# A change to a kernel

A Trainium2 kernel in Tile. Each change is traced through the code before it is run; then its result is given, and at the end why.

## The inputs

From the reference program:

~~~python
D_MODEL = 2048
BATCH = 1
SEQ = 512
DEPTH = 1
DEC_BATCH = 8
DEC_SEQ = 1
PAST_LEN = 4096
PAGE_SIZE = 128
MIX_WIDTH = D_MODEL
DN_WIDTH = MIX_WIDTH // 2
DN_HEADS = 8
DN_HEAD_DIM = DN_WIDTH // DN_HEADS
CONV_W = 4
CHUNK = 64
POOL_WIDTH = MIX_WIDTH - DN_WIDTH
POOL_WINDOWS = (2, 4, 8, 16)
N_POOL_GROUPS = len(POOL_WINDOWS)
POOL_GROUP = POOL_WIDTH // N_POOL_GROUPS
POOL_BUF = max(POOL_WINDOWS) - 1
D_FF = -(-8 * D_MODEL // (3 * 256)) * 256
IN_COLS = 4 * DN_WIDTH + 2 * DN_HEADS + POOL_WIDTH
EPS = 1e-6
kernel_name = "hymba_gdn_pool_decoder_step"
_drawn_inputs = setup_inputs
def setup_inputs(seed: int = 0) -> dict:
    key = jax.random.key(seed)
    ks = jax.random.split(key, 20)
    f32 = jnp.float32
    def nrm(k, shape, scale):
        return jax.random.normal(k, shape, f32) * scale
    x_prompt = nrm(ks[0], (BATCH, SEQ, D_MODEL), 1.0)
    x_sample = nrm(ks[1], (DEC_BATCH, DEC_SEQ, D_MODEL), 1.0)
    state_delta = nrm(ks[2], (DEPTH, DEC_BATCH, DN_HEADS, DN_HEAD_DIM, DN_HEAD_DIM), DN_HEAD_DIM ** -0.5)
    state_conv = nrm(ks[3], (DEPTH, DEC_BATCH, CONV_W - 1, 3 * DN_WIDTH), 1.0)
    state_pool = nrm(ks[4], (DEPTH, DEC_BATCH, POOL_BUF, POOL_WIDTH), 1.0)
    norm_mix = 1.0 + nrm(ks[5], (DEPTH, D_MODEL), 0.02)
    w_in = nrm(ks[6], (DEPTH, D_MODEL, IN_COLS), D_MODEL ** -0.5)
    conv_w = nrm(ks[7], (DEPTH, CONV_W, 3 * DN_WIDTH), CONV_W ** -0.5)
    a_log = jnp.log(jax.random.uniform(ks[8], (DEPTH, DN_HEADS), f32, 1.0, 16.0))
    dt = jnp.exp(jax.random.uniform(ks[9], (DEPTH, DN_HEADS), f32, math.log(1e-3), math.log(1e-1)))
    dt_bias = dt + jnp.log(-jnp.expm1(-dt))
    dn_norm = 1.0 + nrm(ks[10], (DEPTH, DN_HEAD_DIM), 0.02)
    w_pool = nrm(ks[11], (DEPTH, N_POOL_GROUPS, POOL_GROUP, POOL_GROUP), POOL_GROUP ** -0.5)
    pool_scale = 1.0 + nrm(ks[12], (DEPTH, POOL_WIDTH), 0.1)
    w_out = nrm(ks[13], (DEPTH, MIX_WIDTH, D_MODEL), (2 * DEPTH * MIX_WIDTH) ** -0.5)
    norm_ffn = 1.0 + nrm(ks[14], (DEPTH, D_MODEL), 0.02)
    w_gate_up = nrm(ks[15], (DEPTH, D_MODEL, 2 * D_FF), D_MODEL ** -0.5)
    w_down = nrm(ks[16], (DEPTH, D_FF, D_MODEL), (2 * DEPTH * D_FF) ** -0.5)
    norm_final = 1.0 + nrm(ks[17], (D_MODEL,), 0.02)
    return {"x_prompt": x_prompt, "x_sample": x_sample,
            "state_delta": state_delta, "state_conv": state_conv, "state_pool": state_pool,
            "norm_mix": norm_mix, "w_in": w_in, "conv_w": conv_w, "a_log": a_log,
            "dt_bias": dt_bias, "dn_norm": dn_norm, "w_pool": w_pool, "pool_scale": pool_scale,
            "w_out": w_out, "norm_ffn": norm_ffn, "w_gate_up": w_gate_up, "w_down": w_down,
            "norm_final": norm_final}
def setup_inputs(seed=0):
    import zlib
    import numpy as np
    out = dict(_drawn_inputs(seed))
    spreads = {}
    factors = {'dn_norm': 8.0, 'norm_ffn': 5.457, 'norm_final': 2.816}
    for name, (base, spread) in spreads.items():
        noise = np.random.default_rng([zlib.crc32(name.encode()), seed]).standard_normal(out[name].shape)
        drawn = base * np.exp(spread * noise) if base else spread * noise
        out[name] = __import__('jax').numpy.asarray(drawn.astype(out[name].dtype))
    for name, factor in factors.items():
        out[name] = (out[name] * factor).astype(out[name].dtype)
    return out
~~~

## The kernel

This version passes the check below. Parts that the changes do not touch are left out, as marked.

~~~python
from contextlib import ExitStack
import concourse.bass as bass
import concourse.tile as tile
from concourse import mybir
from concourse._compat import with_exitstack
from concourse.masks import make_identity
F32 = mybir.dt.float32
F32R = mybir.dt.float32r
I32 = mybir.dt.int32
AF = mybir.ActivationFunctionType
ALU = mybir.AluOpType
AX = mybir.AxisListType
PSUM = bass.MemoryType.PSUM
DRAM = bass.MemoryType.DRAM
P = 128
D = 2048
KT = D // P
NB = 8
SEQ = 512
NTOK = NB + SEQ
H = 8
NCH = 4
FF = 5632
FT = FF // P
EPS = 1e-6
POOLBUF = 15
# ... lines 27 to 35 stand in the diff
    "qts": 1, "fq": 2, "aq": 1, "vs": 1, "R": 2, "W": 2, "S": 2, "so": 2, "ro": 2, "s0": 2, "s2": 1, "kd": 4, "st": 2,
}
SKEW = 3
AHEAD = 2000
class Weave:
    def __init__(self):
        self.tracks, self.wait, self.now = ([], []), [0, 0], 0
    def add(self, task, track=0, delay=0):
        self.tracks[track].append((task, self.now + delay))
    def step(self):
        self.now += 1
        for i, tasks in enumerate(self.tracks):
            self.wait[i] -= 1
            while tasks and self.wait[i] <= 0 and self.now >= tasks[0][1]:
                n = next(tasks[0][0], None)
                if n is None:
                    tasks.pop(0)
                else:
                    self.wait[i] = n
    def finish(self, track):
        while self.tracks[track]:
            self.step()
@with_exitstack
def decoder_kernel(ctx, tc, x_prompt, x_sample, state_delta, state_conv, state_pool, norm_mix, w_in,
                   conv_w, a_log, dt_bias, dn_norm, w_pool, pool_scale, w_out, norm_ffn, w_gate_up,
                   w_down, norm_final, y_prompt, y_sample, nd_prompt, nc_prompt, np_prompt,
                   nd_sample, nc_sample, np_sample):
    nc = tc.nc
    te, act, dve, pool, sp = nc.tensor, nc.scalar, nc.vector, nc.gpsimd, nc.sync
    const = ctx.enter_context(tc.tile_pool(name="const", bufs=1))
    dram = ctx.enter_context(tc.tile_pool(name="dram", bufs=1, space=DRAM))
    ps_mm = ctx.enter_context(tc.tile_pool(name="ps_mm", bufs=3, space=PSUM))
    ps_dn = ctx.enter_context(tc.tile_pool(name="ps_dn", bufs=5, space=PSUM))
    wpl = ctx.enter_context(tc.tile_pool(name="wpl", bufs=3))
    xs_ = ExitStack()
    xpl = xs_.enter_context(tc.tile_pool(name="xpl", bufs=1))
    mpl = ctx.enter_context(tc.tile_pool(name="mpl", bufs=1, side="right"))
    c1s = ExitStack()
    c1 = c1s.enter_context(tc.tile_pool(name="c1", bufs=1, side="right"))
    def pst():
        return ps_dn.tile([P, 512], F32, tag="dn", name="dn")
# ... lines 77 to 81 left out
    pool.affine_select(out=triu, in_=ones, compare_op=ALU.is_ge, fill=0.0, base=0,
                       pattern=[[1, P]], channel_multiplier=-1)
    stril = c1.tile([P, P], F32, name="stril")
    pool.affine_select(out=stril, in_=ones, compare_op=ALU.is_gt, fill=0.0, base=0,
# ... lines 86 to 88 left out
    pool.affine_select(out=mneg, in_=mneg, compare_op=ALU.is_ge, fill=-30000.0, base=0,
                       pattern=[[1, P]], channel_multiplier=-1)
    striu = c1.tile([P, P], F32, name="striu")
    pool.affine_select(out=striu, in_=ones, compare_op=ALU.is_gt, fill=0.0, base=0,
# ... lines 93 to 95 left out
    for q in range(4):
        r = slice(32 * q, 32 * q + 32)
# ... lines 98 to 103 left out
    xh = xpl.tile([P, KT, NTOK], F32R, name="xh")
    xl = xpl.tile([P, KT, NTOK], F32R, name="xl")
    mixa = mpl.tile([P, 8, NTOK], F32, name="mixa")
    mixb = mpl.tile([P, 8, NTOK], F32, name="mixb")
    mix = [mixa[:, k, :] for k in range(8)] + [mixb[:, k, :] for k in range(8)]
    xhk = [xh[:, k, :] for k in range(KT)]
    xlk = [xl[:, k, :] for k in range(KT)]
    xs_d = dram.tile([KT, P, NTOK], F32, name="xs_d")
    h_d = dram.tile([KT, P, NTOK], F32, name="h_d")
    a_d = dram.tile([FP, P, 8, HALF], F32, name="a_d")
    weave = Weave()
    def granule(view, k0, n, mcols, parts=None):
        raw = wpl.tile([P, HG * P], F32, tag="raw", name="raw")
        hi = wpl.tile([P, HG * P], F32R, tag="hi", name="hi")
        lo = wpl.tile([P, HG * P], F32R, tag="lo", name="lo")
        f = n * mcols
        def load():
            sp.dma_start(raw[:, :f].rearrange("p (k c) -> p k c", k=n), view[:, k0:k0 + n, :])
        def cut(eng):
            if eng is act:
                act.copy(hi[:, :f], raw[:, :f])
            else:
                dve.tensor_tensor(lo[:, :f], raw[:, :f], hi[:, :f].bitcast(F32), op=ALU.subtract)
        if parts is None:
            with tc.high_priority(offset=AHEAD):
                load()
                cut(act)
                cut(dve)
        else:
            parts.append((load, cut))
        return (hi[:, :f].rearrange("p (k c) -> p k c", k=n),
                lo[:, :f].rearrange("p (k c) -> p k c", k=n))
    def weights(view, K, parts=None):
        ng = -(-K // HG)
# ... lines 138 to 140 left out
        for n in sizes:
            hi, lo = granule(view, k0, n, P, parts)
            for j in range(n):
                out.append((hi[:, j, :], lo[:, j, :]))
# ... lines 145 to 148 left out
    def step(acc, w, hi, lo, ci, k):
        c0, c1 = CHUNKS[ci]
        wh, wl = w[k]
        te.matmul(acc[ci], wh, hi[k][:, c0:c1], start=(k == 0), stop=False)
        te.matmul(acc[ci], wh, lo[k][:, c0:c1], start=False, stop=False)
        te.matmul(acc[ci], wl, hi[k][:, c0:c1], start=False, stop=(k == len(w) - 1))
    def product(w, hi, lo, evict, acc=None, done=0, skew=SKEW):
        K = len(w)
        acc = acc or accumulators()
        def finish(ci):
            with tc.high_priority(offset=AHEAD):
                evict(ci, *CHUNKS[ci], acc[ci])
        for i in range(K + skew):
            if i < K:
                if i >= done:
                    step(acc, w, hi, lo, 0, i)
                if i == K - 1:
                    finish(0)
            if i >= skew:
                step(acc, w, hi, lo, 1, i - skew)
                if i < K + skew - 1:
                    weave.step()
        finish(1)
        weave.step()
    def split(hi, lo, src):
        act.copy(hi, src)
        dve.tensor_tensor(lo, src, hi.bitcast(F32), op=ALU.subtract)
    def pow_mhalf(out, src):
        n = src.shape[0]
        pool.tensor_tensor(out, src, mhalf[:n, :src.shape[1]], op=ALU.pow)
# ... lines 179 to 202 left out
    with tc.tile_pool(name="ph0", bufs=2) as ph0, tc.high_priority(offset=10 * AHEAD), tc.manual_schedule():
# ... lines 204 to 212 left out
        def square_sums(ti, eng, cols=slice(0, D), j=0):
            src, out = xts[ti][:, cols], ss0[:, 2 * ti + j:2 * ti + j + 1]
            sq = ph0.tile([P, D], mybir.dt.bfloat16, name=f"sq{j}", bufs=1)[:, :src.shape[1]]
# ... lines 216 to 231 left out
        def rows(ti, pb):
            dve.tensor_copy(rb[:, span(ti)], pb[:, :P])
        class Block:
# ... lines 235 to 240 left out
            def turn(self):
                self.pt = pt = pst()
                for kk in range(4):
                    k = 4 * self.kg + kk
                    te.transpose(pt[:, kk * P:(kk + 1) * P], xts[self.ti][:, k * P:(k + 1) * P], ident)
# ... lines 246 to 270 left out
        for load, cut in parts[:3]:
# ... lines 272 to 287 left out
        def first(ci, k0, k1):
            for k in range(k0, k1):
                step(acc_first, w_first, xhk, xlk, ci, k)
        def second(ci, k0, k1):
            for k in range(k0, k1):
                step(acc_second, w_second, xhk, xlk, ci, k)
# ... lines 294 to 426 left out
    HB = H * NB
# ... lines 428 to 430 left out
    with ExitStack() as p1:
        p1.enter_context(tc.manual_schedule(engines={mybir.EngineType.PE}))
        gt = p1.enter_context(tc.tile_pool(name="gt", bufs=1))
        d1 = p1.enter_context(tc.tile_pool(name="d1", bufs=1))
        def d1tile(tag, shape, name, dtype=F32):
# ... lines 436 to 650 left out
        def keys(h):
            kT, nn = mixb[:, h % 4, 0:SEQ], mixb[:, 4 + h % 4, 0:SEQ]
            kd = kds[h] = d1tile("kd", [P, SEQ], "kd")
            _, dm = decay(h)
# ... lines 655 to 702 left out
        def delta(h, qT, vT):
# ... lines 704 to 751 left out
            S = None
            for c in range(NCH):
# ... lines 754 to 770 left out
                S2 = d1tile("S", [P, P], "S")
# ... lines 772 to 777 left out
                S = S2
# ... lines 779 to 798 left out
        def sample_norms():
# ... lines 800 to 809 left out
            sq = take(192).rearrange("p (a h b) -> p a h b", a=3, h=H)
# ... lines 811 to 835 left out
        def sample_out():
# ... lines 837 to 840 left out
            ks, qs, t1, us = take(HB), take(HB), take(HB), take(HB)
# ... lines 842 to 868 left out
        def conv_out():
            for half in range(2):
                pt = pst()
                te.transpose(pt[:96, 0:P], ccs[:, 4 * half:4 * half + 4, :].rearrange("p b t -> p (b t)"), ident)
                st = d1tile("st", [P, P], "st")
# ... lines 874 to 880 left out
            st = d1tile("st", [P, P], "st")
# ... lines 882 to 889 left out
        def pool_tile(t, operands):
# ... lines 891 to 895 left out
            def evict(ci, c0, c1, acc):
# ... lines 897 to 899 left out
                else:
                    act.copy(pe0[:, 15 + 256:15 + 512], acc)
# ... lines 902 to 905 left out
            while d < win:
                lo = 15 - (win - 2 * d)
                nxt = d1tile("g3", [P, 528], "pes")
                dve.tensor_tensor(nxt[:, lo:527], cur[:, lo:527], cur[:, lo - d:527 - d], op=ALU.add)
# ... lines 910 to 912 left out
            pw = d1tile("s2", [P, NTOK], "pw")
            dve.scalar_tensor_tensor(pw[:, NB:NTOK], cur[:, 15:527], 1.0 / win, pe0[:, 15:527],
                                     op0=ALU.mult, op1=ALU.subtract)
            dve.tensor_tensor(pw[:, 0:NB], spv[:, :, t], pcs[:, :, t], op=ALU.add)
            dve.scalar_tensor_tensor(pw[:, 0:NB], pw[:, 0:NB], 1.0 / win, pcs[:, :, t],
                                     op0=ALU.mult, op1=ALU.subtract)
            hi, lo = operands(t)
            split(hi, lo, pw)
        def pool_mix(gi, dh, dl):
            hi, lo = granule(wpv[:, gi], 0, 2, 256)
            yield 1
            for mo in range(2):
                w = [(hi[:, k, mo * P:(mo + 1) * P], lo[:, k, mo * P:(mo + 1) * P]) for k in range(2)]
                m = 8 + 2 * gi + mo
                for ci, (c0, c1) in enumerate(CHUNKS):
                    acc = {ci: pst()[:, :c1 - c0]}
                    for k in range(2):
                        step(acc, w, dh, dl, ci, k)
                    with tc.high_priority(offset=AHEAD):
                        act.activation(mix[m][:, c0:c1], acc[ci], AF.Copy, scale=pscale(m - 8))
                    yield 1
        def pool_out():
            pt = pst()
            te.transpose(pt[:64, 0:P], pcs.rearrange("p b t -> p (b t)"), ident)
            st = d1tile("st", [P, P], "st")
            dve.tensor_copy(st[:64, :], pt[:64, 0:P])
            for b in range(NB):
                act.dma_start(np_sample[0, b, 14, :].rearrange("(t p) -> t p", p=P), st[8 * b:8 * b + 8, :])
# ... lines 941 to 943 left out
            st = d1tile("st", [P, P], "st")
            dve.tensor_copy(st[:120, :], pt[:120, 0:P])
            sp.dma_start(np_prompt[0, 0].rearrange("j (t p) -> (j t) p", p=P), st[:120, :])
        def qv_tiles(h):
            utf = utfs[h % 2].rearrange("p a c j -> p (a c) j")
            for q in range(4):
                r = slice(32 * q, 32 * q + 32)
                sp.dma_start(utf[r, :, r], ud_d[h, q].rearrange("a c s j -> s (a c) j"))
# ... lines 952 to 957 left out
        for b in range(2):
            for h in range(4 * b, 4 * b + 4):
                qkv_tile(1, h, mixb[:, h % 4, 0:SEQ],
                         *{0: (w_first, acc_first, KT), 1: (w_second, acc_second, 8)}.get(h, ()))
# ... lines 962 to 976 left out
        def operands(t):
            gi = t // 2
            if gi not in splits:
                tags = ("ext", "ext") if gi == 3 else (("aq", "vs"), ("qts", "xt_"))[gi % 2]
                dh = [d1tile(x, [P, NTOK], "dh", F32R) for x in tags]
                dl = [d1tile("kd", [P, NTOK], "dl", F32R) for _ in range(2)]
# ... lines 983 to 989 left out
        order = [*range(8), 14, 15, 12, 13, 10, 11, 8, 9]
        for k in order[:14]:
            split(xhk[k], xlk[k], mix[k])
        w = weights(w_out[0].rearrange("(k p) c -> p k c", p=P)[:, :, 0:P], KT)
        w, his, los = ([x[k] for k in order] for x in (w, xhk, xlk))
        acc_out = accumulators()
        for i in range(KT + SKEW):
            if i == 14:
                weave.finish(1)
                for k in order[14:]:
                    split(xhk[k], xlk[k], mix[k])
            if i < KT:
                step(acc_out, w, his, los, 0, i)
            if i >= SKEW:
                step(acc_out, w, his, los, 1, i - SKEW)
            weave.step()
    c1s.close()
    def stacked(name, bufs=1, side="left"):
        stack = ExitStack()
        return stack, stack.enter_context(tc.tile_pool(name=name, bufs=bufs, side=side, reuse_waits="tile"))
    f12s, f12 = stacked("f12", side="right")
    def form_tiles(pool_, name):
        return tuple(pool_.tile([P, 8, HALF], F32R, name=name + x) for x in "hl")
    forms = {"B11": form_tiles(f12, "b11"), "B21": form_tiles(f12, "b21")}
    p2as, p2a = stacked("p2a", side="right")
    sqa = p2a.tile([P, NTOK], F32, name="sqa")
    rb2 = p2a.tile([P, NTOK], F32, name="rb2")
    sc0s, sc0 = stacked("sc0", side="right")
    wov = w_out[0].rearrange("(k p) c -> p k c", p=P)
    p2s, p2 = stacked("p2", 2, "right")
    def add_squares(m, c0, c1, pool_, sqa):
        if m == 0:
            act.activation(sqa[:, c0:c1], mix[m][:, c0:c1], AF.Square)
        else:
            sq = pool_.tile([P, 264], F32, tag="sq", name="sq", bufs=1)
            act.activation(sq[:, :c1 - c0], mix[m][:, c0:c1], AF.Square)
            dve.tensor_tensor(sqa[:, c0:c1], sqa[:, c0:c1], sq[:, :c1 - c0], op=ALU.add)
    def sample_state(h, hf):
        bs = slice(4 * hf, 4 * hf + 4)
# ... lines 1029 to 1040 left out
    def residual(m):
        xr = p2.tile([P, NTOK], F32, tag="xr", name="xr")
        sp.dma_start(xr, xs_d[m])
        def evict(ci, c0, c1, acc):
            dve.tensor_tensor(mix[m][:, c0:c1], acc, xr[:, c0:c1], op=ALU.add)
            add_squares(m, c0, c1, p2, sqa)
        return evict
    def scaled(m):
        act.activation(mix[m], mix[m], AF.Copy, scale=nffn(m))
    for m in range(KT - 2):
        evict = residual(m)
        if m:
            product(weights(wov[:, :, m * P:(m + 1) * P], KT), xhk, xlk, evict)
            scaled(m - 1)
        else:
            for ci, (c0, c1) in enumerate(CHUNKS):
                evict(ci, c0, c1, acc_out[ci])
        act.dma_start(h_d[m], mix[m])
        sample_state(*divmod(m, 2))
        if m in (6, 13):
            sample_state(*divmod(KT - 2 + m // 7, 2))
    wgv = w_gate_up[0].rearrange("(k p) c -> p k c", p=P)
    FORM = {"M1": ("A11", "B11"), "M2": ("A12", "B21"), "M3": ("S4", "B22"), "M4": ("A22", "T4"),
            "M5": ("S1", "T1"), "M6": ("S2", "T2"), "M7": ("S3", "T3")}
    FIRST = ("M1", "M2", "M4", "M7", "M6", "M5", "M3")
# ... lines 1066 to 1072 stand in the diff
        t = t[:, :src.shape[1] * P]
        sp.dma_start(t.rearrange("p (k c) -> p k c", c=P), src)
        return t
    def cut_raw(raw, pool_=wpl):
        n = raw.shape[1]
        hi = pool_.tile([P, HG * P], F32R, tag="hi", name="hi")[:, :n]
        lo = pool_.tile([P, HG * P], F32R, tag="lo", name="lo")[:, :n]
# ... lines 1080 to 1091 stand in the diff
        def load(self, name, t=None):
            self.raw[name] = load_raw(self.view(int(name[1]) - 1, int(name[2]) - 1), t)
        def cut(self, name, pool_=wpl):
            self.w[name] = cut_raw(self.raw[name], pool_)
        def add(self, name):
            r = self.raw
            a, b, dst, op = {"S3": ("A11", "A21", "A21", ALU.subtract), "S2": ("A22", "S3", "A22", ALU.subtract),
                             "S1": ("S2", "A11", "A11", ALU.add), "S4": ("A12", "S2", "A12", ALU.subtract)}[name]
            r[name] = r[dst]
            dve.tensor_tensor(r[name], r[a], r[b], op=op)
        def multiply(self, n):
            self.bank[n] = pst()[:, :HALF]
            passes(self.bank[n], self.w[FORM[n][0]], FORM[n][1])
        def combine(self, n):
            m1, u2, u3 = (cm[:, q, :] for q in range(3))
            b = self.bank
            if n == "M1":
                act.copy(m1, b[n])
            elif n == "M6":
# ... lines 1111 to 1113 left out
            elif n == "M5":
                self.out(1, 1, u3, b[n])
                dve.tensor_tensor(u2, u2, b[n], op=ALU.add)
            elif n == "M2":
                self.out(0, 0, m1, b[n])
            elif n == "M3":
                self.out(0, 1, u2, b[n])
        def plain(self, hook):
            w = self.w
            a, (b0, *c) = [pst()[:, :HALF] for _ in range(2)], [pst()[:, :HALF] for _ in range(3)]
            passes(a[0], w["A11"], "B11")
            passes(a[1], w["A21"], "B11")
            hook(0)
            for i in range(2):
                act.copy(cm[:, i, :], a[i])
            passes(b0, w["A12"], "B21")
            passes(c[0], w["A11"], "T1", stop=False)
            self.cut("A22")
            hook(1)
            self.out(0, 0, cm[:, 0, :], b0)
            passes(c[1], w["A21"], "T1", stop=False)
            hook(2)
            passes(c[0], w["A12"], "B22", start=False)
            b1 = pst()[:, :HALF]
            passes(b1, w["A22"], "B21")
            hook(3)
            self.out(0, 1, cm[:, 0, :], c[0])
            self.out(1, 0, cm[:, 1, :], b1)
            passes(c[1], w["A22"], "B22", start=False)
            hook(4)
            self.out(1, 1, cm[:, 1, :], c[1])
    def strassen(pairs, r21, hook, extra, order=FIRST):
        steps = [(q, n) for q in range(len(pairs)) for n in (order if q == len(pairs) - 1 else STEADY)]
        def block(i):
            return (pairs[steps[i][0]], FORM[steps[i][1]][0]) if i < len(steps) else (None, "")
        for i, (q, n) in enumerate(steps):
            j = i % 7
            hook(q, j)
            if q + 1 < len(pairs):
                swap = q + 2 == len(pairs) and order is FIRST
                name = {0: "A21", 2: "A11", 3: "A12" if swap else "A22", 4: "A22" if swap else "A12"}.get(j)
                if name:
                    pairs[q + 1].load(name, r21 if name == "A21" else None)
            (p, name), (p4, name4) = block(i + 3), block(i + 4)
            pool_ = extra if i % 4 == 0 else wpl
            if name4 in ("S1", "S2", "S3"):
                p4.add(name4)
            if name and name != "S4":
                p.cut(name, pool_)
            if name4 == "S4":
                p4.add(name4)
            pairs[q].multiply(n)
            pairs[q].combine(n)
            if name == "S4":
                p.cut(name, pool_)
    def gate_out(i, half, a, b):
        c = slice(HALF * half, HALF * half + HALF)
        dve.tensor_tensor(sg[:, i, c], a, b, op=ALU.add)
        act.activation(sg[:, i, c], sg[:, i, c], AF.Silu)
    def up_out(i, half, a, b):
        dve.tensor_tensor(quarters[:, 4 + 2 * i + half, :], a, b, op=ALU.add)
    def ffn_pair(fp, up):
        return Pair(lambda i, j: wgv[:, 8 * j:8 * j + 8, up * FF + (2 * fp + i) * P:up * FF + (2 * fp + i + 1) * P],
                    up_out if up else gate_out)
    gu = [ffn_pair(fp, up) for fp in range(FP) for up in range(2)]
# ... lines 1179 to 1191 stand in the diff
        for j, t0 in enumerate((0, P, HALF - P)):
            te.matmul(pn[:, 2 * j:2 * j + 2], sqa[:, HALF * half + t0:HALF * half + t0 + P], ones[:, 0:2],
                      start=True, stop=True)
        sv = p2a.tile([P, 3], F32, tag="sv", name="sv")
        rv = p2a.tile([P, 3], F32, tag="rv", name="rv")
        dve.tensor_scalar(sv, pn[:, 0:6].rearrange("p (j o) -> p j o", o=2)[:, :, 0], 1.0 / D, EPS,
                          op0=ALU.mult, op1=ALU.add)
        pow_mhalf(rv, sv)
        return rv
    def diagonals(rv):
        dg = p2a.tile([P, HALF], F32, tag="dg", name="dg", bufs=1)
        for j, (t0, n) in enumerate(((0, P), (P, P), (2 * P, HALF - 2 * P))):
            dve.tensor_scalar(dg[:, t0:t0 + n], ident[:, P - n:P], rv[:, j:j + 1], None, op0=ALU.mult)
        return dg
    def spread(half, dg):
        pb = pst()[:, :HALF]
        te.matmul(pb, ones, dg, start=True, stop=True)
        act.copy(rb2[:, HALF * half:HALF * half + HALF], pb)
    def part(hk, half, k0=0, k1=8):
        return (mixa, mixb)[hk][:, k0:k1, HALF * half:HALF * half + HALF]
    def normed(hk, half):
        rb = rb2[:, HALF * half:HALF * half + HALF]
        n = 3 if hk else 4
        for k0 in (0, n):
            x = part(hk, half, k0, k0 + n)
            dve.tensor_tensor(x, x, rb.rearrange("p (o c) -> p o c", o=1).broadcast_to([P, n, HALF]), op=ALU.mult)
# ... lines 1218 to 1220 left out
    def subtract(dst, a, b):
        for r in (slice(0, 4), slice(4, 8)):
            dve.tensor_tensor(dst[:, r, :], a[:, r, :], b[:, r, :], op=ALU.subtract)
    def cut_form(name, src):
        hi, lo = forms[name]
        cuts = [slice(k, k + 2) for k in range(0, 8, 2)]
        for r in cuts:
            act.copy(hi[:, r, :], src[:, r, :])
        for r in cuts:
            dve.tensor_tensor(lo[:, r, :], src[:, r, :], hi[:, r, :].bitcast(F32), op=ALU.subtract)
    last_m = (KT - 2, KT - 1)
    raw = {(m, q): load_raw(wov[:, 8 * q:8 * q + 8, m * P:(m + 1) * P]) for m in last_m for q in range(2) if (m, q) != (KT - 1, 1)}
    wo = {(m, 0): cut_raw(raw[m, 0]) for m in last_m[:1]}
    raw[KT - 1, 1] = load_raw(wov[:, 8:16, (KT - 1) * P:KT * P])
    wo[KT - 2, 1] = cut_raw(raw[KT - 2, 1])
    gu[0].load("A11")
    wo[KT - 1, 0] = cut_raw(raw[KT - 1, 0])
    gu[0].load("A21")
    wo[KT - 1, 1] = cut_raw(raw[KT - 1, 1], sc0)
    gu[0].load("A12")
    evs = {m: residual(m) for m in last_m}
    scaled(KT - 3)
    acc = {}
    def columns(m, ci, k0, k1):
        c0, c1 = CHUNKS[ci]
        if k0 == 0:
            acc[m, ci] = ps_mm.tile([P, c1 - c0], F32, tag="mm", name="mm")
        for k in range(k0, k1):
            wh, wl = (x[:, k % 8, :] for x in wo[m, k // 8])
            te.matmul(acc[m, ci], wh, xhk[k][:, c0:c1], start=k == 0, stop=False)
            te.matmul(acc[m, ci], wh, xlk[k][:, c0:c1], start=False, stop=False)
            te.matmul(acc[m, ci], wl, xhk[k][:, c0:c1], start=False, stop=k == KT - 1)
    def finish(m, ci):
        c0, c1 = CHUNKS[ci]
        evs[m](ci, c0, c1, acc[m, ci])
        act.dma_start(h_d[m][:, c0:c1], mix[m][:, c0:c1])
# ... lines 1257 to 1260 left out
    columns(KT - 2, 1, 0, 5)
    rv = roots(0)
    columns(KT - 2, 1, 5, 11)
    spread(0, diagonals(rv))
    columns(KT - 2, 1, 11, KT)
    normed(0, 0)
    gu[0].cut("A11")
    gu[0].load("A22")
    cut_form("B11", part(0, 0))
    finish(KT - 2, 1)
    columns(KT - 1, 1, 0, KT)
    gu[0].cut("A21")
    gu[1].load("A11")
    finish(KT - 1, 1)
    normed(1, 0)
    xs_.close()
    p2s.close()
# ... lines 1278 to 1284 stand in the diff
        forms[x] = form_tiles(fl, x)
    fls["T4"], fl = stacked("flT4")
    t4h = fl.tile([P, 8, HALF], F32R, name="T4h")
    g1, g2, g3 = ([pst()[:, :HALF] for _ in range(2)] for _ in range(3))
    passes(g1[0], gu[0].w["A11"], "B11")
    passes(g1[1], gu[0].w["A21"], "B11", ks=range(4))
    rv = roots(1)
    gu[0].cut("A12")
    gu[1].load("A21")
    passes(g1[1], gu[0].w["A21"], "B11", ks=range(4, 8))
    dg = diagonals(rv)
    cut_form("B21", part(1, 0))
    spread(1, dg)
    gu[0].cut("A22", sc0)
    gu[1].load("A12")
    passes(g2[0], gu[0].w["A12"], "B21")
    passes(g2[1], gu[0].w["A22"], "B21")
    for j in range(2):
        act.copy(cm[:, j, :], g1[j])
    normed(0, 1)
    subtract(part(0, 0), part(0, 1), part(0, 0))
    cut_form("T1", part(0, 0))
    for j in range(2):
        gate_out(j, 0, cm[:, j, :], g2[j])
    passes(g3[0], gu[0].w["A11"], "T1", stop=False)
    passes(g3[1], gu[0].w["A21"], "T1", stop=False)
    normed(1, 1)
    cut_form("B22", part(1, 1))
    passes(g3[0], gu[0].w["A12"], "B22", start=False)
    passes(g3[1], gu[0].w["A22"], "B22", start=False)
    gu[1].cut("A11")
    gu[1].load("A22")
    subtract(part(0, 1), part(1, 1), part(0, 1))
    gu[1].cut("A21")
    gu[2].load("A11")
    cut_form("T3", part(0, 1))
    for j in range(2):
        gate_out(j, 1, cm[:, j, :], g3[j])
    gu[1].cut("A12")
    subtract(part(1, 1), part(1, 1), part(0, 0))
    cut_form("T2", part(1, 1))
    sc0s.close()
    p2as.close()
    flls, fll = stacked("fll", side="right")
    forms["T4"] = (t4h, fll.tile([P, 8, HALF], F32R, name="T4l"))
    subtract(part(1, 0), part(1, 0), part(1, 1))
    def second(step):
        if step == 0:
            gu[2].load("A22")
            cut_form("T4", part(1, 0))
            gu[2].load("A21", fb[:, 0:1024])
        elif step == 1:
            gu[2].load("A12")
        elif step == 2:
            gu[2].cut("A11")
            gu[2].add("S3")
        elif step == 3:
            gu[2].cut("A22")
        else:
# ... lines 1344 to 1436 stand in the diff
            m, c0, c1, _ = ready.pop(0)
            x = mix[m][:, c0:c1]
            sq = sq2 if m == 0 else wdp.tile([P, NTOK], F32, tag="sq", name="sq")
            act.activation(sq[:, c0:c1], x, AF.Square)
            act.activation(x, x, AF.Copy, scale=nfin(m))
            if m:
                adding.append((sq[:, c0:c1], sq2[:, c0:c1]))
    def add_up(eng=pool):
        while adding:
# ... lines 1446 to 1470 stand in the diff
            elif x[0] in "A-":
                p.cut(x.strip("-"))
            elif x[0] == "S":
# ... lines 1474 to 1494 stand in the diff
        clock[0] += 1
# ... lines 1496 to 1518 stand in the diff
        for j, t in enumerate(tiles):
            te.matmul(pn[:NT, 2 * j:2 * j + 2], sq2[:, NT * t:NT * t + NT], ones[:, 0:2], start=True, stop=True)
        sv = wdp.tile([P, 3], F32, tag="sv", name="sv", bufs=2)
        rv = wdp.tile([P, 3], F32, tag="rv", name="rv", bufs=2)
        dve.tensor_scalar(sv[:NT, :n], pn[:NT, 0:2 * n].rearrange("p (j o) -> p j o", o=2)[:, :, 0], 1.0 / D, EPS,
                          op0=ALU.mult, op1=ALU.add)
# ... lines 1525 to 1531 stand in the diff
                te.transpose(pt[:, kk * P:(kk + 1) * P], mix[4 * kg + kk][:, NT * t:NT * t + NT], ident)
            o = ot[:, 512 * kg:512 * (kg + 1)]
            if kg % 2 == 0:
                act.activation(o, pt, AF.Copy, scale=r)
            else:
                dve.tensor_scalar(o, pt, r, None, op0=ALU.mult)
                c = slice(512 * (kg - 1), 512 * (kg + 1))
                if t == 0:
                    sp.dma_start(y_sample.rearrange("b s d -> (b s) d")[:, c], ot[:NB, c])
                r0 = max(NT * t, NB)
                sp.dma_start(y_prompt[0][r0 - NB:NT * t + NT - NB, c], ot[r0 - NT * t:, c])
    rv = token_roots((0, 1))
    tokens(0, rv[0])
    tokens(1, rv[1])
# ... lines 1546 to 1552 stand in the diff
_OUTS = [((1, 512, 2048), 'float32'), ((8, 1, 2048), 'float32'), ((1, 1, 8, 128, 128), 'float32'),
         ((1, 1, 3, 3072), 'float32'), ((1, 1, 15, 1024), 'float32'), ((1, 8, 8, 128, 128), 'float32'),
         ((1, 8, 3, 3072), 'float32'), ((1, 8, 15, 1024), 'float32')]
def kernel(**inputs):
    import numpy as _np
    import concourse.bacc as _bacc
    import concourse.tile as _tile
    from concourse import mybir as _mybir
    from concourse.bass_utils import run_bass_kernel_spmd as _run
    nc = _bacc.Bacc("TRN2", target_bir_lowering=False, num_devices=1)
    arrays, args = {}, []
    for name in _INS:
        a = _np.ascontiguousarray(inputs[name])
        arrays[f"in_{name}_dram"] = a
        args.append(nc.dram_tensor(f"in_{name}_dram", a.shape, _mybir.dt.from_np(a.dtype), kind="ExternalInput").ap())
    for i, (shape, dtype) in enumerate(_OUTS):
        dt = _mybir.dt.from_np(_np.dtype(dtype))
        args.append(nc.dram_tensor(f"out_{i}_dram", shape, dt, kind="ExternalOutput").ap())
# ... lines 1571 to 1573 left out
    return tuple(r.results[0][f"out_{i}_dram"] for i in range(len(_OUTS)))
~~~

## The check

Each version is built for the chip and then run in the instruction-level simulator with its race detector on. The run must end, and the outputs must be finite and agree with the reference within bounds. A version can fail by a data race, a semaphore race, a deadlock, NaN or inf, wrong values, a read of memory that it has not written, or a refusal by the build. The simulator fills memory that was never written with NaN and refuses most reads of bytes that still belong to an earlier tile. Tile gives a tile its slot at its first write; tiles of one tag take their slots in the order in which the code first writes them, while other ready work may be reordered; a deadlock over slots is found when the kernel is built. The race detector takes semaphore waits and drains, with what follows from them, as order. Queue order serves between TensorE's matmuls and transposes, except in the row-tile case below; on another engine it does not order a compute instruction's write after an earlier compute instruction's read, whatever the distance. It also counts as data races, when nothing orders them, two engines on one PSUM bank and 32-partition quadrant, reads included; two matmuls from different row tiles of one tiling mode into one bank and quadrant; and two Pool instructions in which different Q7 cores both read or both write the same 16 partitions, the cores being counted from each operand's start partition. A wait on an engine's compute instruction covers its earlier compute instructions. Most reads of SBUF or PSUM bytes last written under another tensor's name are refused, padding included.

## Change 1, to the kernel above

~~~diff
--- before.py
+++ after.py
@@ -27,9 +27,7 @@
 CHUNKS = ((0, 264), (264, 520))
 HALF = NTOK // 2
 FP = FT // 2
-PF = 6
-DP = 2
-READY = (0, 0, 0, 1, 2, 3, 3)
+SIZES = (7, 7, 8)
 HG = 8
 BUFS = {
     "ext": 2, "y": 1, "ys": 2, "g3": 3, "junk": 1, "ss": 2, "rr": 2, "nb": 1, "u": 1, "tm": 2, "xt_": 1, "uu": 2,
@@ -1066,7 +1064,7 @@
     STEADY = ("M1", "M4", "M7", "M6", "M5", "M2", "M3")
     fb = mixb.rearrange("p k c -> p (k c)")
     quarters = mixa[:, 0:4, :].rearrange("p k c -> p (k c)").rearrange("p (q c) -> p q c", q=8)
-    rows = [mixa[:, 4:6, :], mixa[:, 6:8, :], mixb[:, 2:4, :], mixb[:, 4:6, :], mixb[:, 6:8, :]]
+    rows = [mix[m] for m in (4, 5, 10, 11, 12, 13, 14, 15)]
     def load_raw(src, t=None):
         if t is None:
             t = wpl.tile([P, HG * P], F32, tag="raw", name="raw")
@@ -1080,12 +1078,12 @@
         act.copy(hi, raw)
         dve.tensor_tensor(lo, raw, hi.bitcast(F32), op=ALU.subtract)
         return [x.rearrange("p (k c) -> p k c", c=P) for x in (hi, lo)]
-    def passes(acc, w, form, start=True, stop=True, ks=range(8)):
+    def passes(acc, w, form, start=True, stop=True, ks=None):
         (wh, wl), (xf, xg) = w, forms[form]
-        for k in ks:
+        for k in ks or range(wh.shape[1]):
             te.matmul(acc, wh[:, k, :], xf[:, k, :], start=start and k == 0, stop=False)
             te.matmul(acc, wh[:, k, :], xg[:, k, :], start=False, stop=False)
-            te.matmul(acc, wl[:, k, :], xf[:, k, :], start=False, stop=stop and k == 7)
+            te.matmul(acc, wl[:, k, :], xf[:, k, :], start=False, stop=stop and k == wh.shape[1] - 1)
     class Pair:
         def __init__(self, view, out):
             self.view, self.out, self.raw, self.w, self.bank = view, out, {}, {}, {}
@@ -1179,13 +1177,11 @@
     def gated(fp):
         dve.tensor_tensor(quarters[:, 0:4, :], quarters[:, 4:8, :],
                           sg.rearrange("p i (h c) -> p (i h) c", h=2), op=ALU.mult)
-        if fp >= PF:
-            q = quarters
-            pool.tensor_tensor(q[:, 4:8:2, :], q[:, 1:4:2, :], q[:, 0:2, :], op=ALU.subtract)
-            pool.tensor_tensor(q[:, 5, :], q[:, 3, :], q[:, 4, :], op=ALU.subtract)
-            pool.tensor_tensor(q[:, 7, :], q[:, 2, :], q[:, 5, :], op=ALU.subtract)
-        n = 8 if fp >= PF else 4
-        pool.dma_start(a_d[fp][:, 0:n, :], quarters[:, 0:n, :])
+        q = quarters
+        pool.tensor_tensor(q[:, 4:8:2, :], q[:, 1:4:2, :], q[:, 0:2, :], op=ALU.subtract)
+        pool.tensor_tensor(q[:, 5, :], q[:, 3, :], q[:, 4, :], op=ALU.subtract)
+        pool.tensor_tensor(q[:, 7, :], q[:, 2, :], q[:, 5, :], op=ALU.subtract)
+        pool.dma_start(a_d[fp], q)
     ctx.enter_context(tc.manual_schedule())
     def roots(half):
         pn = pst()
@@ -1278,7 +1274,6 @@
     cms, cmp_ = stacked("cmp")
     cm = cmp_.tile([P, 3, HALF], F32, name="cm")
     sg = cmp_.tile([P, 2, NTOK], F32, name="sg")
-    xcs, xcp = stacked("xc")
     fls = {}
     for x in ("B22", "T1", "T2", "T3"):
         fls[x], fl = stacked("fl" + x)
@@ -1344,93 +1339,26 @@
             gu[2].cut("S3")
             gu[2].add("S2")
     gu[1].plain(second)
-    slots, late = [], []
-    def load_slot(i):
-        sp.dma_start(rows[i % 5], a_d[i][:, 0:4, :].rearrange("p (k h) c -> p k (h c)", k=2))
-    def fill_slot(i):
-        t, st = slots[i], rows[i % 5]
-        act.copy(t[:, :, 0, :], st)
-        dve.tensor_tensor(t[:, :, 1, :], st, t[:, :, 0, :].bitcast(F32), op=ALU.subtract)
-        if i + 5 < PF:
-            load_slot(i + 5)
-    def during(q, j):
-        pair = q + 2
-        if j == 1 and pair % 2 == 0:
-            gated(pair // 2 - 1)
-        if pair == len(gu) - 1:
-            if j == 0:
-                for i in range(5):
-                    load_slot(i)
-            elif j == 3:
-                flls.close()
-                fls["T4"].close()
-                f12s.close()
-                ar = ctx.enter_context(tc.tile_pool(name="ar", bufs=1, side="right", reuse_waits="tile"))
-                late.append(ar)
-                slots.extend(ar.tile([P, 2, 2, NTOK], F32R, name=f"s{i}") for i in range(PF))
-            for i in range(READY[max(j - 1, 0)], READY[j]):
-                fill_slot(i)
-            for i in ((), (), (), (0,), (1, 2), (), ())[j]:
-                chunk_load(i)
-            if j == 5:
-                chunk_cut(0)
-    wdv = w_down[0].rearrange("(k p) c -> p k c", p=P)
-    chunk = {}
-    def chunk_load(g):
-        m, h = divmod(g, 2)
-        chunk[g] = load_raw(wdv[:, PF * h:PF * h + PF, m * P:(m + 1) * P])
-    def chunk_cut(g):
-        chunk[g] = cut_raw(chunk[g])
-    strassen(gu[2:], fb[:, 0:1024], during, xcp)
-    gated(FP - 1)
-    for x in ("T3", "T2", "T1", "B22"):
-        fls[x].close()
-    xcs.close()
-    cms.close()
-    wdp = ctx.enter_context(tc.tile_pool(name="wd", bufs=1, reuse_waits="tile"))
-    cm = wdp.tile([P, 3, HALF], F32, name="cm2")
-    r21 = wdp.tile([P, HG * P], F32, name="r21")
+    wds, wdp = stacked("wd", side="right")
     sq2 = wdp.tile([P, NTOK], F32, name="sq2")
-    stage = [stacked("st")]
-    fm = ctx.enter_context(tc.tile_pool(name="fm", bufs=1, side="right", reuse_waits="tile"))
-    for x in ("B11", "B21", "T1", "B22"):
-        forms[x] = form_tiles(fm, "d" + x)
     QUARTER = ("B11", "B12", "B21", "B22", "T1", "T2", "T3", "T4")
+    wdq = w_down[0].rearrange("(q j p) c -> p q j c", j=2, p=P)
+    stage, spare = [], []
     def fill(name, part_):
         hi, lo = forms[name]
-        for r in range(0, 8, 2):
-            st = stage[-1][1].tile([P, NTOK], F32, tag="st", name="st", bufs=4).rearrange("p (k c) -> p k c", k=2)
-            fp = PF + 8 * part_ + r
-            pool.dma_start(st, a_d[fp:fp + 2, :, QUARTER.index(name), :].rearrange("k p c -> p k c"))
-            act.copy(hi[:, r:r + 2, :], st)
-            dve.tensor_tensor(lo[:, r:r + 2, :], st, hi[:, r:r + 2, :].bitcast(F32), op=ALU.subtract)
-    for i in range(3, PF):
-        fill_slot(i)
-    for m in range(3):
-        sp.dma_start(mix[m], h_d[m])
-    acc = None
-    for g in range(2 * KT):
-        m, h = divmod(g, 2)
-        if g + 1 < 2 * KT:
-            chunk_cut(g + 1)
-        if g + 3 < 2 * KT:
-            chunk_load(g + 3)
-        if h == 0:
-            acc = [pst()[:, :HALF] for _ in range(2)]
-            if m + 3 < KT:
-                sp.dma_start(mix[m + 3], h_d[m + 3])
-        for ci in range(2):
-            c = slice(HALF * ci, HALF * ci + HALF)
-            for k in range(PF):
-                (wh, wl), x = (t[:, k, :] for t in chunk[g]), slots[(PF * h + k) // 2][:, k % 2]
-                te.matmul(acc[ci], wh, x[:, 0, c], start=h == k == 0, stop=False)
-                te.matmul(acc[ci], wh, x[:, 1, c], start=False, stop=False)
-                te.matmul(acc[ci], wl, x[:, 0, c], start=False, stop=h == 1 and k == PF - 1)
-            if h:
-                dve.tensor_tensor(mix[m][:, c], mix[m][:, c], acc[ci], op=ALU.add)
-        if g in (4, 11, 18, 25):
-            fill(("B11", "B21", "T1", "B22")[g // 7], 0)
-    wdq = w_down[0].rearrange("(q j p) c -> p q j c", j=2, p=P)
+        n = SIZES[part_]
+        for r in range(0, n, 2):
+            k = min(2, n - r)
+            if part_ == 0:
+                st = rows[len(spare) % len(rows)]
+                spare.append(name)
+            else:
+                st = stage[-1][1].tile([P, NTOK], F32, tag="st", name="st", bufs=4)
+            st = st.rearrange("p (k c) -> p k c", k=2)[:, 0:k, :]
+            fp = sum(SIZES[:part_]) + r
+            pool.dma_start(st, a_d[fp:fp + k, :, QUARTER.index(name), :].rearrange("k p c -> p k c"))
+            act.copy(hi[:, r:r + k, :], st)
+            dve.tensor_tensor(lo[:, r:r + k, :], st, hi[:, r:r + k, :].bitcast(F32), op=ALU.subtract)
     ready, adding, clock = [], [], [0]
     def squares(now=False):
         if ready and (now or ready[0][3] < clock[0]):
@@ -1446,25 +1374,25 @@
             sq, total = adding.pop(0)
             eng.tensor_tensor(total, total, sq, op=ALU.add)
     def down_pair(part_, mp):
-        q0 = PF + 8 * part_
+        q0, q1 = sum(SIZES[:part_]), sum(SIZES[:part_ + 1])
         def out(i, half, a, b):
             m, c0 = 2 * mp + i, HALF * half
             x = mix[m][:, c0:c0 + HALF]
             dve.tensor_tensor(x, x, a, op=ALU.add)
             dve.tensor_tensor(x, x, b, op=ALU.add)
-            if part_ == DP - 1:
-                if mp == 7:
+            if part_ == len(SIZES) - 1:
+                if mp == ORDER[-1]:
                     ready.append((m, c0, c0 + HALF, clock[0]))
                 elif half:
                     ready.append((m, 0, NTOK, clock[0]))
-        return Pair(lambda i, j: wdq[:, q0:q0 + 8, j, (2 * mp + i) * P:(2 * mp + i + 1) * P], out)
-    dps = [[down_pair(part_, mp) for mp in range(8)] for part_ in range(DP)]
+        return Pair(lambda i, j: wdq[:, q0:q1, j, (2 * mp + i) * P:(2 * mp + i + 1) * P], out)
+    ORDER = (3, 2, 5, 6, 7, 4, 0, 1)
+    dps = [[down_pair(part_, mp) for mp in ORDER] for part_ in range(len(SIZES))]
+    r21s = fb[:, 0:HG * P], sg.rearrange("p i c -> p (i c)")[:, 0:HG * P]
     TAIL = {0: ("+A21",), 2: ("+A11",), 3: ("+A12",), 4: ("+A22",), 5: ("A11",), 6: ("A21",)}
     LAST = {0: ("+A11", "+A21", "+A12", "T3"), 1: ("+A22", "B11"), 2: ("A11",), 3: ("T1", "A21"), 4: ("B21", "A12")}
-    NEXT = {0: ("+A11", "+A22", "+A21"), 1: ("+A12",), 2: ("A11", "S3"), 3: ("A22",), 4: ("-S3", "S2")}
-    HEAD = {1: ("T4",), 2: ("T3",), 3: ("T2",)}
-    SECOND = {0: ("B22",), 2: ("T2",)}
-    def turn(events, p, part_=0):
+    HEAD = {0: ("B22", "+A11", "+A22", "+A21"), 1: ("+A12",), 2: ("A11", "S3"), 3: ("A22",), 4: ("-S3", "S2", "T2")}
+    def turn(events, p, r21, part_=0):
         for x in events:
             if x[0] == "+":
                 p.load(x[1:], r21 if x == "+A21" else None)
@@ -1474,21 +1402,29 @@
                 p.add(x)
             else:
                 fill(x, part_)
-    for k, x in enumerate(("T3", "T2", "T4")):
-        forms[x] = tuple(late[0].tile([P, 8, HALF], F32R, name=f"d{x}{y}", tag=f"s{2 * k + z}")
-                         for z, y in enumerate("hl"))
-    turn(("+A11", "+A21", "+A12", "+A22", "A11", "A21", "A12"), dps[0][0])
-    def first(step):
-        turn(NEXT.get(step, ()), dps[0][1])
-        turn(HEAD.get(step, ()), None, 0)
-    def tail(q, j):
-        if q == 5:
-            turn(TAIL.get(j, ()), dps[0][7])
-    def last(step):
-        turn(LAST[step], dps[1][0], 1)
-    def second(step):
-        turn(SECOND.get(step, ()), None, 1)
-        turn(NEXT.get(step, ()), dps[1][1])
+    def run(pairs, r21, hook=None, order=FIRST, last=None):
+        if stage:
+            stage.pop()[0].close()
+        def during(q, j):
+            if hook:
+                hook(q, j)
+            if last and q == len(pairs) - 1:
+                turn(TAIL.get(j, ()), last, r21)
+        xcs, xcp = stacked("xc")
+        strassen(pairs, r21, during, xcp, order)
+        xcs.close()
+        stage.append(stacked("st"))
+    def cross(part_, last, done=None):
+        r21, r21_ = r21s if part_ == 0 else r21s[1:] * 2
+        last.cut("A12")
+        fill("T4", part_)
+        last.plain(lambda step: turn(LAST[step], dps[part_][0], r21, part_))
+        if done:
+            done()
+        dps[part_][0].plain(lambda step: turn(HEAD[step], dps[part_][1], r21_, part_))
+    def hidden(q, j):
+        if j == 1 and q % 2 == 0:
+            gated(q // 2)
     def sums(q, j):
         add_up(pool if q < 6 else dve)
         squares(q == 6 and j > 4)
@@ -1496,23 +1432,25 @@
         if q == 6 and j == 5:
             squares(True)
             add_up(dve)
-    def run(part_, n, hook, order=FIRST):
-        stage.pop()[0].close()
-        xcs, xcp = stacked("xc2")
-        strassen(dps[part_][1:n], r21, hook, xcp, order)
-        xcs.close()
-        stage.append(stacked("st2"))
-    dps[0][0].plain(first)
-    run(0, 7, tail, STEADY)
-    dps[0][7].cut("A12")
-    fill("T4", 1)
-    dps[0][7].plain(last)
-    dps[1][0].plain(second)
-    run(1, 8, sums)
+    run(gu[2:-1], r21s[0], hidden, STEADY, gu[-1])
+    for m in (6, 7):
+        pool.dma_start(mix[m], h_d[m])
+    cross(0, gu[-1], lambda: gated(FP - 1))
+    for mp in ORDER[1:]:
+        for m in (2 * mp, 2 * mp + 1):
+            pool.dma_start(mix[m], h_d[m])
+    for part_ in range(1, len(SIZES)):
+        run(dps[part_ - 1][1:-1], r21s[1], None, STEADY, dps[part_ - 1][-1])
+        cross(part_, dps[part_ - 1][-1])
+    run(dps[-1][1:], r21s[1], sums)
     for _ in range(2):
         squares(True)
         add_up(dve)
+    stage.pop()[0].close()
+    for x in ("T4", "T3", "T2"):
+        fls[x].close()
     NT = NTOK // 5
+    fins, fin = stacked("fin")
     def token_roots(tiles):
         pn = pst()
         n = len(tiles)
@@ -1525,7 +1463,7 @@
         pow_mhalf(rv[:NT, :n], sv[:NT, :n])
         return {t: rv[:NT, j:j + 1] for j, t in enumerate(tiles)}
     def tokens(t, r):
-        ot = late[0].tile([P, D], F32, name=f"ot{t}", tag=f"s{(4, 5, 0, 1, 2)[t]}")[:NT]
+        ot = fin.tile([P, D], F32, name=f"ot{t}")[:NT]
         for kg in range(4):
             pt = pst()[:NT]
             for kk in range(4):
@@ -1546,7 +1484,12 @@
     rv = token_roots((2, 3, 4))
     for t in (2, 3, 4):
         tokens(t, rv[t])
-    stage.pop()[0].close()
+    fins.close()
+    for x in ("T1", "B22"):
+        fls[x].close()
+    cms.close()
+    for x in (wds, flls, f12s):
+        x.close()
 _INS = ['x_prompt', 'x_sample', 'state_delta', 'state_conv', 'state_pool', 'norm_mix', 'w_in', 'conv_w',
         'a_log', 'dt_bias', 'dn_norm', 'w_pool', 'pool_scale', 'w_out', 'norm_ffn', 'w_gate_up', 'w_down',
         'norm_final']
~~~

### Trace

1. Hunks in order.
 - Constants: `PF`, `DP`, `READY` become `SIZES = (7, 7, 8)`.
 - `rows` becomes eight single tiles, mix 4, 5, 10 to 15.
 - `passes` takes its length from `wh.shape[1]`.
 - `gated` always writes eight quarters to `a_d[fp]`.
 - The early `xc` pool goes.
 - The plain first part of the down product goes, along with `slots`, `ar` and `fm`. `fill` now handles 7 or 8 blocks, and `sq2` sits in a right-side pool `wd`.
 - `down_pair` uses `SIZES` and a new `ORDER = (3, 2, 5, 6, 7, 4, 0, 1)`. `r21s` reuses `fb` and `sg`.
 - `turn` gains the parameter `r21`, `run` is rewritten, and `cross` and `hidden` are new drivers.
 - Output tiles `ot` move to `fin`, and the closes are reordered.

2. Sizes: 7+7+8 = 22 = `FP`. Part 0 takes fp 0..6, part 1 takes 7..13 and part 2 takes 14..21. In `fill` with n = 7, r is 0, 2, 4, 6 and k is 2, 2, 2, 1. The stage view `[:, 0:k, :]` and the slice `hi[:, 6:7, :]` agree. `load_raw` gives 7*128 columns and `cut_raw` keeps them, so `wh.shape[1]` is 7. The last matmul has `k == 6` with stop, and the unwritten eighth block of a form is not read in parts 0 and 1. Part 2 fills all eight. Closed.

3. `gated` on Pool: `q[:, 1:4:2]` and `q[:, 0:2]` are two quarters each, and the output `q[:, 4:8:2]` is quarters 4 and 6. Quarter 5 is q3-q4 and quarter 7 is q2-q5. These are SBUF operands on all partitions, so each Q7 core reads its own 16, and the arithmetic is unchanged from the removed branch. The DMA shape is [P, 8, HALF] on both sides.

4. Which fp does `hidden` gate? `gu[2:-1]` has 41 pairs, q = 0..40. At q = 0, j = 1 it does `gated(0)`, whose up pair `gu[1]` is complete. At q = 2 it does `gated(1)`, with `gu[3]` done. At q = 40, the gate pair of fp 21, it does `gated(20)`, before any `gate_out` of that pair: in STEADY the first output comes after M1, at M6. fp 21 is gated in `done`, after the plain of `gu[-1]`. Part 0 fills read fp 0..6 only. The order holds.

5. Do the staging rows collide with live mix tiles? `quarters` is mix 0..3, `fb[:, 0:1024]` lies in mix 8 and 9, and mix 6 and 7 are loaded before `cross(0)`. Staging uses 4, 5, 10..15. The remaining `h_d` loads follow `cross(0, ...)`, so Tile sees them after the last fills (T2 at HEAD 4), after `gated(21)` has read `quarters`, and after the cut of `fb`. Nothing live is overwritten.

6. `r21s[1]` is `sg`. In `cross(0)` LAST uses `fb`, and HEAD uses `sg` only after `done()` has gated fp 21. Its width is 2*520 = 1040 >= 1024. Closed.

7. Form refills in `last.plain`: hook 0 fills T3, which plain never uses. Hook 1 fills B11 after both B11 passes. Hook 3 fills T1 after both T1 uses, and also after `passes(b1, ..., "B21")`. Hook 4 fills B21. B22 waits for hook 0 of the next plain, after the last B22 pass and ahead of that plain's own B22 use. T4 is filled before plain, and T2 at HEAD 4. Each form has its new data before its next read.

8. Pool nesting: the left side is cmp, flB22, flT1, flT2, flT3, flT4, then xc or st. The closes run st, T4, T3, T2, then fin opens and closes, then T1, B22, cms. The right side is f12, fll, wd and closes wd, fll, f12. Both are last-in first-out.

9. Space at the fullest point of the changed part, per partition: mix 33280, `wpl` 3*12288 = 36864, seven forms at 16640 = 116480, cm and sg 7296, st 4*2080 = 8320, wd 2080+2080+64+64 = 4288. The total is 206528 bytes against about 212,800, leaving about 6,300 for `const`. The lines declaring `const` are left out, so this stays a small risk. Later `fin` needs 5*8192 = 40960, while T4h, T3, T2 and st release 8320+33280+8320.

10. Now the sum of squares under `ORDER`. Who writes `sq2` first? The unchanged lines in `squares` are `sq = sq2 if m == 0 else wdp.tile(...)`, then a Square into `sq`, then `if m: adding.append((sq[:, c0:c1], sq2[:, c0:c1]))`. `add_up` does `eng.tensor_tensor(total, total, sq, op=ALU.add)`. Only m == 0 initialises `sq2`.

11. By hand for part 2: `dps[2][0]` has mp = 3, so its `out` appends (6, 0, 520) and (7, 0, 520) to `ready`. Then `run(dps[-1][1:], r21s[1], sums)` starts. The first pops by `squares` take m = 6 and then 7. For m = 6, `sq` is a fresh `wdp` tile, and the pair (`sq`, `sq2`) is queued. The next `add_up(pool)` reads `sq2` in all 520 columns. mp = 0 stands at index 6 of `ORDER`, index 5 of this run, so m = 0 is squared far later.

12. Is there an earlier write to `sq2`? The new code declares `sq2 = wdp.tile([P, NTOK], F32, name="sq2")` with no memset. Neither the hunks nor the quoted unchanged lines write it between that and the use. The `add_up` at pair 0 is thus the first access: a read of bytes never written under that name, which had earlier belonged to p2a, sc0 or p2 tiles. In addition, when m = 0 comes, its Square overwrites `sq2` and drops the sums of m = 6, 7, 4, 5, 10..15, 8, 9, so the final norm would be wrong even with zeroed memory.

13. Weighing: the `sq2` read occurs on every schedule. The space for `const` is only a possibility, and the form, staging and gating changes close. The forecast is a refusal at, or NaN from, the unwritten `sq2` read in the first `add_up`. The wrong final norm lies behind it.

Verdict before the run: it reads memory that it has not written, or goes out of bounds (chance of passing: 4 in 100).

### Result

The version read memory that it had not written, or went out of bounds.

~~~text
RuntimeError: Attempt to read data for sbuf tensor sq2_10379 (id: 1040) accessed memory that's potentially conflicting with
  - hi_9913 (line 1076, id: 1018)
~~~

## Trying a fix

Steps 10 to 12 found it: `sq2_10379` (id 1040) is read by the first `add_up` before any write. The conflicting `hi_9913` (line 1076, id 1018) is an earlier `cut_raw` tile. The first tile squared, m = 6 under `ORDER`, must initialise `sq2`.

~~~diff
--- before.py
+++ after.py
@@ -1365,8 +1365,8 @@
             m, c0, c1, _ = ready.pop(0)
             x = mix[m][:, c0:c1]
-            sq = sq2 if m == 0 else wdp.tile([P, NTOK], F32, tag="sq", name="sq")
+            sq = sq2 if m == 2 * ORDER[0] else wdp.tile([P, NTOK], F32, tag="sq", name="sq")
             act.activation(sq[:, c0:c1], x, AF.Square)
             act.activation(x, x, AF.Copy, scale=nfin(m))
-            if m:
+            if sq is not sq2:
                 adding.append((sq[:, c0:c1], sq2[:, c0:c1]))
     def add_up(eng=pool):
~~~

The plain of `dps[2][0]` queues (6, 0, 520) first, so its Square writes all 520 columns of `sq2` before m = 7 is added. m = 0 now becomes an ordinary addend, so no sum is dropped. No tile or byte is added. The remaining risk is a fault after the first `add_up`, hidden until now, in the final tokens or in values; the pass is likely. Chance of passing: 85 in 100.

The patched version passed the check.

The run confirms that letting m = 6 start `sq2` removes the refused read and leaves outputs within bounds; the patched version was not run on a chip. The patch cures the fault: m = 0 is now added instead of overwriting the sum. It gives up nothing of the change. The two changed lines were tested only together, so neither is proven alone.

## Why change 1 failed

The rule is the check's: most reads of bytes last written under another tensor's name are refused, this add's among them, so `sq2` must be written before the first add reads it. Here the first tile to arrive does so and the others add to it; a zero fill ahead of the adds would also do, if every tile then adds. Before the change, `for mp in range(8)` made m = 0 the first to arrive.

A chip would be harmed too, by the code alone (not run): stale bytes would enter `sq2`, and the later Square of m = 0 would replace them together with the squares of thirteen earlier tiles, so the final norm would be wrong.

The trace in hindsight. Steps 10 to 12 decided it. Steps 10 and 11 hold, and so does the unwritten read in step 12, but its list of dropped sums leaves out m = 1: in `STEADY` the M5 output makes m = 1 ready two steps before the M3 output makes m = 0 ready, so m = 1 is added before the Square of m = 0. The failing version reached the simulator, so the build found space, and the doubt in step 9 over the left-out `const` lines is settled. The pass of the patched version bears out steps 2 to 8 for these inputs in the simulator only.

To carry over. When a change reorders the loop that produces tiles, look for code that picks the accumulator's first write by a fixed index, and check that this index is still the first to arrive.
